# A change to a kernel

A Trainium2 kernel in raw Bass. Each change is traced through the code before it is run; then its result is given, and at the end why.

## The inputs

From the reference program:

~~~python
D_MODEL = 1024
BATCH = 1
SEQ = 128
DEPTH = 1
DEC_BATCH = 1
DEC_SEQ = 1024
PAST_LEN = 128
GRID_W = 64
EPS = 1e-6
NEG_INF = -1e30
NA_HEADS = 6
NA_DIM = 64
NA_WIDTH = NA_HEADS * NA_DIM
NA_ROWS = 8
NA_COLS = 16
NA_QBLOCK = 16
NA_KBLOCK = 32
RPB_ROWS = 2 * NA_ROWS - 1
RPB_COLS = 2 * NA_COLS - 1
CTX_QBLOCK = 128
ML_HEADS = 4
ML_DIM = 96
ML_WIDTH = ML_HEADS * ML_DIM
ML_CHUNK = 64
ML_FORGET_BIAS = 3.0
POOL_WINDOWS = (2, 4, 8, 16)
POOL_GROUPS = 4
POOL_DIM = 64
POOL_WIDTH = POOL_GROUPS * POOL_DIM
MIX_WIDTH = NA_WIDTH + ML_WIDTH + POOL_WIDTH
N_GATE_COLS = 4 * ML_HEADS
IN_COLS = 3 * NA_WIDTH + 4 * ML_WIDTH + N_GATE_COLS + POOL_WIDTH
N_EXPERTS = 16
N_EXPERT_GROUPS = 4
EXPERTS_PER_GROUP = N_EXPERTS // N_EXPERT_GROUPS
TOP_K = 2
D_EXPERT = 512
ADA_DIM = 6 * D_MODEL
kernel_name = 'hybrid_na_mlstm_pool_moe_diffusion_step'
~~~

The reference program's inputs, by name, type and shape:

~~~text
x_prompt: float32 [1, 128, 1024]
x_sample: float32 [1, 1024, 1024]
cache_k_attn: float32 [1, 1, 128, 6, 64]
cache_v_attn: float32 [1, 1, 128, 6, 64]
state_mlstm_C: float32 [1, 1, 2, 4, 96, 96]
state_mlstm_n: float32 [1, 1, 2, 4, 96]
state_mlstm_m: float32 [1, 1, 2, 4]
c: float32 [1, 1024]
c_ctx: float32 [1024]
w_ada: float32 [1, 1024, 6144]
b_ada: float32 [1, 6144]
norm1: float32 [1, 1024]
w_in: float32 [1, 1024, 2960]
b_in: float32 [1, 2960]
rpb: float32 [1, 6, 15, 31]
ml_norm: float32 [1, 384]
w_pool: float32 [1, 4, 64, 64]
pool_scale: float32 [1, 256]
w_out: float32 [1, 1024, 1024]
norm2: float32 [1, 1024]
w_router: float32 [1024, 16]
b_router: float32 [16]
w_gate: float32 [1, 16, 1024, 512]
w_up: float32 [1, 16, 1024, 512]
w_down: float32 [1, 16, 512, 1024]
final_norm: float32 [1024]
~~~

## The kernel

This version passes the check below. Parts that the changes do not touch are left out, as marked.

~~~python
from contextlib import ExitStack
import numpy as np
import concourse.bass as bass
from concourse import mybir
F32 = mybir.dt.float32
U32 = mybir.dt.uint32
I32 = mybir.dt.int32
ALU = mybir.AluOpType
ACT = mybir.ActivationFunctionType
AX = mybir.AxisListType
P = 128
D = 1024
KD = D // P
LAT, CTX = 1024, 128
TOK = LAT + CTX
NT = TOK // P
# ... lines 17 to 19 left out
BANK = 512
SB_COLUMNS = 52992
HEADS, HD = 6, 64
# ... lines 23 to 30 left out
MH, MD = 4, 96
# ... lines 32 to 36 left out
N_GATES = 16
C_QA, C_KA, C_VA = 0, AW, 2 * AW
C_QB = 3 * AW
C_KB, C_VB, C_OB, C_TAIL = C_QB + MW, C_QB + 2 * MW, C_QB + 3 * MW, C_QB + 4 * MW
TAIL = N_GATES + PW
NE, EG, EPG, DF = 16, 4, 4, 512
# ... lines 43 to 47 left out
MAX_CHUNKS = (2 * TOK - NE) // CHUNK + NE
MIN_CHUNKS = 2 * TOK // CHUNK
CHUNKS = MAX_CHUNKS + 2
# ... lines 51 to 54 left out
        self.engine, self.sem, self.n = engine, sem, 0
# ... lines 56 to 61 left out
    def link(self, instruction):
        self.add(instruction)
        self.settle()
# ... lines 65 to 67 left out
    def take(self, shape, rows=P):
        n = int(np.prod(shape))
        a = self.tensor[0:rows, self.at:self.at + n]
        self.at += n
        self.high = max(self.high, self.at)
        assert self.at <= self.columns, (self.at, self.columns)
        if len(shape) == 2:
            a = a.rearrange("p (a b) -> p a b", a=shape[0])
        if len(shape) == 3:
            a = a.rearrange("p (a b c) -> p a b c", a=shape[0], b=shape[1])
        return a
def bc(ap, shape):
    return ap.to_broadcast(list(shape))
def program(nc, x_all, cache_k, cache_v, state_C, state_n, state_m, c_both, w_ada, b_ada, norm1, w_in, b_in,
            rpb_pad, ml_norm, w_pool, pool_scale, w_out, norm2, w_router, b_router, w_gate, w_up, w_down,
            final_norm, k_ident, k_upper, k_sel, k_scanmask, k_reset, k_winmask, k_band, k_chunk_ids, k_token_ids,
            y_all, out_k, out_v, out_C, out_n, out_m):
    ctx = ExitStack()
    with ctx, nc.allow_non_contiguous_dma(reason="biases, states and modulation inputs as columns"):
        sb = ctx.enter_context(nc.sbuf_tensor("sb", [P, SB_COLUMNS], F32))
        ps = ctx.enter_context(nc.psum_tensor("ps", [P, 8 * BANK], F32))
        ar = Arena(sb, SB_COLUMNS)
        def sem(name):
            return ctx.enter_context(nc.semaphore(name))
        def bank(n, cols=BANK, at=0):
            return ps[:, n * BANK + at:n * BANK + at + cols]
# ... lines 94 to 96 left out
        slot_token = nc.dram_tensor("slot_token", [SLOTS, 1], I32, kind="Internal").ap()
        slot_y = nc.dram_tensor("slot_y", [SLOTS, D], F32, kind="Internal").ap()
        ident = ar.take([P])
        gate = [ar.take([NT]) for _ in range(2)]
        slot = [ar.take([NT]) for _ in range(2)]
        chunk_tab = ar.take([2 * CHUNKS + 1 + NE]).bitcast(I32)
        tile_of, code_of = (chunk_tab[:, n * CHUNKS:(n + 1) * CHUNKS] for n in range(2))
        n_chunks, last_chunk = chunk_tab[:, 2 * CHUNKS:2 * CHUNKS + 1], chunk_tab[:, 2 * CHUNKS + 1:]
        ss2, ln2, y2, t2 = (ar.take([NT]) for _ in range(4))
        ysb = ar.take([NT * MH])
        const_ready = sem("const_ready")
        zero_ready = sem("zero_ready")
        slots_zeroed = sem("slots_zeroed")
        out_stored = sem("out_stored")
        stored = [0]
        ar.columns -= NT * MW
        og = sb[:, ar.columns:ar.columns + NT * MW].rearrange("p (t n) -> p t n", t=NT)
        start_h = ar.at
        ar.take([KD, TOK])
        mark_h = ar.at
        x_res = ar.take([NT, D])
        ss, lnv, y0, nt1 = (ar.take([NT]) for _ in range(4))
        sq_junk = ar.take([D])
        cc = ar.take([2, KD])
        ce = ar.take([2, KD])
        ada = [ar.take([KD, BANK]) for _ in range(2)]
        brow = ar.take([6 * D])
        nrow = ar.take([2, D])
# ... lines 125 to 135 left out
        squares, mean_ready, guess_ready = sem("n1_squares"), sem("n1_mean"), sem("n1_guess")
        MOD_BLOCKS, EARLY_BLOCKS, AHEAD = 6 * D // BANK, 2 * D // BANK, 2
        ada_src = w_ada.rearrange("(k p) n -> p k n", p=P)
        def load_ada(sp, n):
            if n >= 2:
                sp.wait_ge(mod_mm, n - 1)
            sp.dma_start(ada[n % 2], ada_src[:, :, n * BANK:(n + 1) * BANK]).then_inc(ada_loaded[n % 2], 16)
# ... lines 143 to 150 left out
        def read_ada(dve, n):
            dve.wait_ge(mod_mm, n + 1)
            cols_n = slice(n * BANK, (n + 1) * BANK)
            nc.vector.tensor_tensor(mrow[0:2, cols_n], bank(2 + n % 2)[0:2], brow[0:2, cols_n], ALU.add).then_inc(mod_evac, 1)
        def scale_ada(part, v):
            row = mrow[0:2, part * D:(part + 1) * D]
            nc.vector.scalar_tensor_tensor(out=row, in0=row, scalar=1.0, in1=nrow[0:2, v],
                                           op0=ALU.add, op1=ALU.mult).then_inc(mod_ready, 1)
        def newton(st, y, t, ms):
            st.link(nc.vector.tensor_tensor(t, y, y, ALU.mult))
            st.link(nc.vector.scalar_tensor_tensor(out=t, in0=t, scalar=-0.5, in1=ms, op0=ALU.mult, op1=ALU.mult))
            st.link(nc.vector.scalar_tensor_tensor(out=y, in0=t, scalar=1.5, in1=y, op0=ALU.add, op1=ALU.mult))
        with nc.Block() as block:
            @block.sync
            def _(sp):
                for v in range(2):
                    sp.dma_start(cc[:, v, :], c_both[v].rearrange("(k p) -> p k", p=P)).then_inc(c_ready, 16)
                sp.dma_start(brow[0:2], bass.AP(b_ada.tensor, 0, [[0, 2], [1, 6 * D]])).then_inc(c_ready, 16)
                for v, n in enumerate((norm1, norm2)):
                    sp.dma_start(nrow[0:2, v], bass.AP(n.tensor, 0, [[0, 2], [1, D]])).then_inc(c_ready, 16)
                for n in range(EARLY_BLOCKS + AHEAD):
                    load_ada(sp, n)
                sp.wait_ge(mod_ready, 1)
                sp.dma_start(mod_rows[:, 0:2 * D], mrow[0:2, 0:2 * D]).then_inc(mod_stored, 16)
                sp.wait_ge(mod_stored, 16)
            @block.scalar
            def _(act):
                st = Steps(act, act_mod)
                act.dma_start(ident, k_ident).then_inc(const_ready, 16)
                act.wait_ge(c_ready, 16 * 5)
                nc.scalar.activation(ce, cc, ACT.Exp, scale=-1.0).then_inc(silu_exp, 1)
# ... lines 182 to 186 left out
                for t in range(NT):
                    if t:
                        st.settle()
                    st.add(nc.scalar.activation(sq_junk, x_res[:, t, :], ACT.Square, accum_out=ss[:, t:t + 1]))
                st.settle()
                nc.scalar.activation(sq_junk[:, 0:1], ss[:, 0:1], ACT.Square).then_inc(squares, 1)
                act.wait_ge(mean_ready, 1)
                st.link(nc.scalar.activation(lnv, ss, ACT.Ln))
                nc.scalar.activation(y0, lnv, ACT.Exp, scale=-0.5).then_inc(guess_ready, 1)
                act.wait_ge(const_ready, 16)
            @block.vector
            def _(dve):
                st = Steps(dve, dve_mod)
                dve.wait_ge(silu_exp, 1)
                st.link(nc.vector.tensor_scalar(ce, ce, 1.0, None, ALU.add))
                st.link(nc.vector.reciprocal(ce, ce))
# ... lines 203 to 208 left out
                nc.vector.tensor_scalar(ss, ss, 1.0 / D, EPS, ALU.mult, ALU.add).then_inc(mean_ready, 1)
                dve.wait_ge(guess_ready, 1)
                newton(st, y0, nt1, ss)
            @block.tensor
            def _(pe):
                pe.wait_ge(silu_done, 1)
                for n in range(EARLY_BLOCKS):
                    multiply_ada(pe, n)
        def mod_row(part):
            return bass.AP(mod_rows.tensor, part * D, [[0, P], [6 * D, 2], [1, D]])
        def side(t):
            return 1 if t == CTX_TILE else 0
# ... lines 221 to 223 left out
        def norm_stage(tag, x, rinv, rows_of, nat, outT, sp_more=None, pe_more=None, dve_more=None, dve_last=None, pool_more=None, pe_first=None, dve_first=None, rows=None):
# ... lines 225 to 234 left out
            with nc.Block() as block:
                @block.sync
                def _(sp):
                    if not rows:
                        load_rows_of((scale_row, shift_row), rows_of, sp, row_loaded)
                    if sp_more:
                        sp_more(sp)
                @block.scalar
                def _(act):
                    for t in range(NT):
                        act.wait_ge(turned, t + 1)
                        for half in range(2):
                            ins = nc.scalar.activation(
                                outT[:, 4 * half:4 * half + 4, t * P:(t + 1) * P],
                                bank(4 * (t % 2) + half).rearrange("p (k t) -> p k t", k=4), ACT.Copy)
                        ins.then_inc(copied, 1)
                @block.gpsimd
                def _(pool):
                    if pool_more:
                        pool_more(pool, nat_ready)
# ... lines 255 to 290 left out
        def rest_sp(sp):
            for n in range(FROM, MOD_BLOCKS):
                load_ada(sp, n)
            sp.dma_start(rpb_rows, bass.AP(rpb_pad.tensor, 0, [[PADW, HEADS * RPB_R], [0, GRID_W], [1, PADW]])).then_inc(mod_stored, 16)
# ... lines 295 to 317 left out
        ar.at = mark_h
# ... lines 319 to 348 left out
        with nc.Block() as block:
            @block.sync
            def _(sp):
                src = w_in.rearrange("(k p) n -> p k n", p=P)
                sp.dma_start(mln, bass.AP(ml_norm.tensor, 0, [[0, P], [1, MW]])).then_inc(bias_loaded, 16)
                sp.dma_start(bias_a, b_in[0:2 * AW].rearrange("(b p) -> p b", p=P)).then_inc(bias_loaded, 16)
                sp.dma_start(bias_b[0:MD], b_in[C_QB:C_QB + 2 * MW].rearrange("(b p) -> p b", p=MD)).then_inc(bias_loaded, 16)
                for c0, at in ofs.items():
                    n = TAIL if c0 == C_TAIL else MW
                    sp.dma_start(bias_row[:, at:at + n], bass.AP(b_in.tensor, c0, [[0, P], [1, n]])).then_inc(bias_loaded, 16)
# ... lines 359 to 386 left out
            def _(pool):
                nc.gpsimd.memset(zero_tile, 0.0).then_inc(zero_ready, 1)
                nc.gpsimd.memset(qaT, 0.0).then_inc(sig_in, 1)
                nc.gpsimd.memset(vb, 1.0).then_inc(sig_in, 1)
                nc.gpsimd.memset(gi, 0.0).then_inc(sig_in, 1)
                nc.gpsimd.memset(gf, 0.0).then_inc(sig_in, 1)
                pool.wait_ge(zero_ready, 1)
                pool.dma_start(slot_token.rearrange("(p c) o -> p (c o)", p=P), zero_tile[:, 0:N_SLOT_TILES].bitcast(I32)).then_inc(slots_zeroed, 16)
                with pool.Fori(MIN_TILES, N_SLOT_TILES) as j:
                    pool.dma_start(slot_y[bass.ds(j * P, P), :], zero_tile).then_inc(slots_zeroed, 16)
                pool.wait_ge(slots_zeroed, 16 * (1 + N_SLOT_TILES - MIN_TILES))
            @block.scalar
            def _(act):
                act.wait_ge(proj_evac, last_of[1] + 1)
                nc.scalar.activation(og, og, ACT.Exp, scale=-1.0).then_inc(sig_exp, 1)
            @block.vector
            def _(dve):
# ... lines 404 to 406 left out
                for i, (g, b, m, t0, tn) in enumerate(units):
# ... lines 408 to 410 left out
                    if groups[g][0] == "T":
                        if c0 < C_VA:
                            dst, bias = (qaT if c0 == C_QA else kaT), bias_a[:, (c0 // P) + b:(c0 // P) + b + 1]
                            scale = HD ** -0.5 if c0 == C_QA else 1.0
                        else:
                            col = (0 if c0 == C_QB else MH) + b
                            dst, bias = (qbT if c0 == C_QB else kbT), bias_b[0:MD, col:col + 1]
                            scale = float(MD) ** -0.5 if c0 == C_QB else 1.0
                        if c0 == C_QA:
                            for half in range(2):
                                rows = slice(HD * half, HD * half + HD)
                                ins = nc.vector.tensor_scalar(qaT[rows, 2 * b + half, t0:t0 + tn], p[rows, 0:tn], bias[rows],
                                                              scale, ALU.add, ALU.mult)
                        else:
                            ins = nc.vector.tensor_scalar(dst[0:m, b, t0:t0 + tn], p[0:m, 0:tn], bias, scale, ALU.add, ALU.mult)
                    else:
                        row = bias_row[:, ofs[c0]:ofs[c0] + m]
                        if c0 == C_VA:
                            ins = nc.vector.tensor_tensor(va[:, b, :], p[:, 0:m], row, ALU.add)
                        elif c0 == C_VB:
                            ins = nc.vector.tensor_tensor(vb[:, b, :, 0:MD], p[:, 0:m].rearrange("p (h d) -> p h d", h=MH),
                                                          row.rearrange("p (h d) -> p h d", h=MH), ALU.add)
                        elif c0 == C_OB:
                            ins = nc.vector.tensor_tensor(og[:, b, :], p[:, 0:m], row, ALU.add)
                        else:
# ... lines 436 to 440 left out
                            ins = nc.vector.tensor_tensor(pin[:, b, :], p[:, N_GATES:TAIL], row[:, N_GATES:TAIL], ALU.add)
                    ins.then_inc(proj_evac, 1)
# ... lines 443 to 449 left out
        ar.at = start_h
        mix = ar.take([NT, D])
        ar.at = after_proj
# ... lines 453 to 464 left out
        def load_table(sp, h):
            for half in range(2):
                for s0, n, dr in ((0, EDGE_SLOTS, 1 - half), (EDGE_SLOTS, INNER_ROWS, 3 - half)):
                    src = bass.AP(rpb_rows.tensor, (h * RPB_R + dr) * GRID_W * PADW + GRID_W - 1,
                                  [[PADW - 1, GRID_W], [GRID_W * PADW, n], [1, GRID_W]])
                    sp.dma_start(tab[h % 2][GRID_W * half:GRID_W * (half + 1), s0:s0 + n, :], src).then_inc(tab_in[h % 2], 16)
# ... lines 471 to 480 left out
        with nc.Block() as block:
            @block.sync
            def _(sp):
                sp.dma_start(band, k_band).then_inc(pool_in, 16)
                sp.dma_start(wp[0:PD], w_pool.rearrange("g c e -> c g e")).then_inc(pool_in, 16)
                sp.dma_start(ps_row, bass.AP(pool_scale.tensor, 0, [[0, P], [1, PW]])).then_inc(pool_in, 16)
                sp.dma_start(ck, cache_k).then_inc(att_in, 16)
                sp.dma_start(cv, cache_v).then_inc(att_in, 16)
                sp.dma_start(winmask, k_winmask).then_inc(att_in, 16)
                load_table(sp, 0)
# ... lines 491 to 513 left out
            def _(act):
                for t in range(NT):
                    act.wait_ge(pool_mm, t + 1)
                    if t >= 2:
                        act.wait_ge(pool_y, t - 1)
                    nc.scalar.activation(pT[t % 2][0:PD], bank(t % 2)[0:PD].rearrange("p (g t) -> p g t", g=PG),
                                         ACT.Copy).then_inc(pool_cp, 1)
            @block.vector
            def _(dve):
                for t in range(NT):
                    dve.wait_ge(pool_y, t + 1)
                    nc.vector.tensor_tensor(mix[:, t, AW + MW:D], bank(2 + t % 2)[:, 0:PW], ps_row, ALU.mult).then_inc(pool_out, 1)
        ar.at = mark
        ar.at = after_attention_in
        SW_ = INNER_ROWS * GRID_W + P
        sc = [ar.take([SW_]) for _ in range(2)]
        ar.at = after_proj
# ... lines 531 to 534 left out
        ar.at = att_high
# ... lines 536 to 550 left out
        with nc.Block() as block:
# ... lines 552 to 565 left out
            def _(pool):
                pool.wait_ge(att_in, 48)
                for h in range(HEADS):
                    pool.wait_ge(tab_in[h % 2], 64 * (h // 2 + 1))
                    nc.gpsimd.tensor_tensor(tab[h % 2], tab[h % 2], winmask, ALU.add).then_inc(tab_ready, 1)
# ... lines 571 to 575 left out
            def _(pe):
# ... lines 577 to 583 left out
                def score(i):
# ... lines 585 to 596 left out
                    nc.tensor.matmul(bank(base + 1)[:, n - BANK:n - BANK + P], q, ckT[:, h // 2, :], start=True, stop=True).then_inc(s_mm, 1)
# ... lines 598 to 629 left out
            def _(act):
                for i, u in enumerate(att):
# ... lines 632 to 641 left out
                    nc.scalar.activation(pt[i % 2][:, 0:c, :], bank(4)[:, 0:c * P].rearrange("p (j t) -> p j t", j=c), ACT.Copy).then_inc(p_cp_act, 1)
            @block.vector
            def _(dve):
# ... lines 645 to 648 left out
                def bias_and_max(i):
# ... lines 650 to 658 left out
                    if n:
                        ins = nc.vector.tensor_tensor_reduce(
# ... lines 661 to 692 left out
        ar.at = after_mlstm_in
# ... lines 694 to 700 left out
        ar.columns = ar_top.at
# ... lines 702 to 710 left out
        with nc.Block() as block:
            @block.sync
            def _(sp):
                sp.dma_start(selm, k_sel).then_inc(g_in, 16)
                sp.dma_start(reset[0:64], k_reset).then_inc(g_in, 16)
                sp.wait_ge(ml_gates, 1)
                for way in range(2):
                    sp.dma_start(m0[32 * way:32 * way + MH], state_m[way, :, None]).then_inc(g_in, 16)
                sp.wait_ge(ml_gates, 8)
                sp.dma_start(out_m[0, :, None], mT[0:MH, TOK - 1:TOK]).then_inc(out_stored, 16)
                sp.dma_start(out_m[1, :, None], mT[32:32 + MH, LAT:LAT + 1]).then_inc(out_stored, 16)
                stored[0] += 32
                sp.wait_ge(out_stored, stored[0])
# ... lines 724 to 757 left out
            def _(act):
# ... lines 759 to 761 left out
                nc.scalar.activation(w1[0:64], w1[0:64], ACT.Ln, bias=1.0).then_inc(f_exp, 1)
                for h in range(MH):
                    act.wait_ge(kq_mm, h + 1)
                    nc.scalar.activation(sw[:, h], ps[:, 4 * (h % 2) * BANK:4 * (h % 2) * BANK + TOK].rearrange("p (c t) -> p c t", c=NT),
                                         ACT.Copy).then_inc(kq_cp, 1)
                for t in range(NT):
                    act.wait_ge(kn_turned, t + 1)
                    nc.scalar.activation(knat[:, t, :], bank(3 + 4 * (t % 2))[:, 0:MW], ACT.Copy).then_inc(kn_cp, 1)
                act.wait_ge(a_rdy, 1)
                nc.scalar.activation(w1[0:64], w1[0:64], ACT.Exp).then_inc(e_rdy, 1)
                nc.scalar.activation(w2[0:64], w2[0:64], ACT.Exp).then_inc(e_rdy, 1)
                nc.scalar.activation(gfT[0:64], mT[0:64], ACT.Exp, scale=-1.0).then_inc(e_rdy, 1)
            @block.vector
            def _(dve):
# ... lines 776 to 779 left out
                nc.vector.tensor_copy(giT[0:64], ps[0:64, 0:TOK]).then_inc(g_copied, 1)
                nc.vector.tensor_copy(gfT[0:64], ps[0:64, 4 * BANK:4 * BANK + TOK]).then_inc(g_copied, 1)
# ... lines 782 to 818 left out
        ar.at = keep
# ... lines 820 to 830 left out
        with nc.Block() as block:
            @block.sync
            def _(sp):
                sp.dma_start(scanmask, k_scanmask).then_inc(sm_in, 16)
                for way in range(2):
                    sp.dma_start(cs[0:MD, MH * way:MH * way + MH, 0:MD], state_C[way].rearrange("h d e -> d h e")).then_inc(c_in, 16)
                    sp.dma_start(cs[0:MD, MH * way:MH * way + MH, MD], state_n[way].rearrange("h d -> d h")).then_inc(c_in, 16)
            @block.gpsimd
            def _(pool):
                pool.wait_ge(sm_in, 16)
                for n, r in enumerate(row_order):
                    way, h = divmod(r, MH)
                    if n >= 2:
                        pool.wait_ge(ew_add, n - 1)
                    nc.gpsimd.tensor_tensor(am[n % 2], bc(scanmask[:, way:way + 1, :], (P, NT, P)),
                                            bc(cols[:, :, 0, 32 * way + h:32 * way + h + 1], (P, NT, P)), ALU.add).then_inc(am_rdy, 1)
            @block.tensor
            def _(pe):
                for n, r in enumerate(row_order):
                    if n >= 2:
                        pe.wait_ge(ew_add, n - 1)
                    for t0, tn in ((0, 512), (512, 512), (1024, 128)):
                        at = 4 * (n % 2) * BANK + t0
                        last = nc.tensor.matmul(ps[:, at:at + tn], selm[:, r, :], r1[:, t0:t0 + tn], start=True, stop=True)
                    last.then_inc(bc_mm, 1)
            @block.scalar
            def _(act):
                for n in range(8):
                    act.wait_ge(ew_add, n + 1)
                    nc.scalar.activation(ew[n % 2], ew[n % 2], ACT.Exp).then_inc(ew_exp, 1)
            @block.vector
            def _(dve):
# ... lines 863 to 870 left out
                for n, r in enumerate(row_order):
# ... lines 872 to 877 left out
        ar.at = keep_s
# ... lines 879 to 886 left out
        wo_at = max(ar.at + NT * MH * 3, mark_h + 2 * NT * D + 4 * D)
        assert wo_at + KD * BANK <= ar.columns
        wo = [sb[:, wo_at + n * KD * BANK:wo_at + (n + 1) * KD * BANK].rearrange("p (k n) -> p k n", k=KD) for n in range(2)]
        wo_src = w_out.rearrange("(k p) n -> p k n", p=P)
        wo_in = [sem("wo_in0"), sem("wo_in1")]
        ssb, lnb, tb = (ar.take([NT * MH]) for _ in range(3))
        sc_mm, sc_used, c_new, hb_mean, hb_guess, hb_sq, c_ctx_rdy, kw_rdy = (sem(n) for n in (
            "scan_mm", "scan_used", "state_new", "hb_mean", "hb_guess", "hb_squares", "ctx_state_ready", "keys_weighted"))
        dve_scan, act_scan = sem("dve_scan"), sem("act_scan")
        order = [(CTX_TILE, 0), (CTX_TILE, 1)]
        for c in range(8):
            order += [(c, 0), (7 - c, 1)]
        hb = mix[:, :, AW:AW + MW]
        def whole_after(t):
            return 1 + max(i for i, (u, _) in enumerate(order) if u == t)
        with nc.Block() as block:
            @block.sync
            def _(sp):
                sp.dma_start(wo[0], wo_src[:, :, 0:BANK]).then_inc(wo_in[0], 16)
                sp.wait_ge(c_ctx_rdy, 2)
                for way in range(2):
                    sp.dma_start(out_C[way].rearrange("h d e -> d h e"), cctx[0:MD, MH * way:MH * way + MH, 0:MD]).then_inc(out_stored, 16)
                    sp.dma_start(out_n[way].rearrange("h d -> d h"), cctx[0:MD, MH * way:MH * way + MH, MD]).then_inc(out_stored, 16)
                stored[0] += 64
                sp.wait_ge(out_stored, stored[0])
            @block.gpsimd
            def _(pool):
                for i, (t, way) in enumerate(order):
                    if i >= KW_RING:
                        pool.wait_ge(sc_mm, i - KW_RING + 1)
                    nc.gpsimd.tensor_tensor(kw[i % KW_RING].rearrange("p (h d) -> p h d", h=MH),
                                            knat[:, t, :].rearrange("p (h d) -> p h d", h=MH),
                                            bc(cols[:, t, 3, 32 * way:32 * way + MH][:, :, None], (P, MH, MD)), ALU.mult).then_inc(kw_rdy, 1)
            @block.tensor
            def _(pe):
                pe.wait_ge(c_in, 64)
                for i, (t, way) in enumerate(order):
# ... lines 924 to 936 left out
            def _(act):
                st = Steps(act, act_scan)
                for t in sorted(range(NT), key=whole_after):
                    act.wait_ge(sc_used, whole_after(t))
                    for h in range(MH):
                        st.link(nc.scalar.activation(sq, hb[:, t, h * MD:(h + 1) * MD], ACT.Square, accum_out=ssb[:, MH * t + h:MH * t + h + 1]))
                nc.scalar.activation(sq[:, 0:1], ssb[:, 0:1], ACT.Square).then_inc(hb_sq, 1)
                act.wait_ge(hb_mean, 1)
                st.link(nc.scalar.activation(lnb, ssb, ACT.Ln))
                nc.scalar.activation(ysb, lnb, ACT.Exp, scale=-0.5).then_inc(hb_guess, 1)
            @block.vector
            def _(dve):
                st = Steps(dve, dve_scan)
                dve.wait_ge(c_in, 64)
                p4 = lambda n, rows=P: bank(n)[0:rows, 0:MH * MA].rearrange("p (h e) -> p h e", h=MH)
                for i, (t, way) in enumerate(order):
# ... lines 953 to 967 left out
                    st.link(nc.vector.reciprocal(dn, dn))
# ... lines 969 to 974 left out
                        nc.vector.tensor_tensor(dst, dst, num[:, :, 0:MD], ALU.add).then_inc(sc_used, 1)
                dve.wait_ge(sc_used, len(order))
                dve.wait_ge(hb_sq, 1)
                nc.vector.tensor_scalar(ssb, ssb, 1.0 / MD, EPS, ALU.mult, ALU.add).then_inc(hb_mean, 1)
                dve.wait_ge(hb_guess, 1)
                st.link(nc.vector.tensor_tensor(tb, ysb, ysb, ALU.mult))
                st.link(nc.vector.scalar_tensor_tensor(out=tb, in0=tb, scalar=-0.5, in1=ssb, op0=ALU.mult, op1=ALU.mult))
                st.link(nc.vector.scalar_tensor_tensor(out=ysb, in0=tb, scalar=1.5, in1=ysb, op0=ALU.add, op1=ALU.mult))
        ar.at = mark_h
        ar.columns = SB_COLUMNS - NT * MW
        x1 = ar.take([NT, D])
        h2 = ar.take([NT, D])
        after_x1 = ar.at
        n2_rows = (ar.take([2, D]), ar.take([2, D]))
        after_rows = ar.at
        ar.at = wo_at + 2 * KD * BANK
# ... lines 991 to 997 left out
        sq2, mean2, guess2 = sem("n2_squares"), sem("n2_mean"), sem("n2_guess")
        with nc.Block() as block:
            @block.sync
            def _(sp):
                sp.dma_start(wo[1], wo_src[:, :, BANK:2 * BANK]).then_inc(wo_in[1], 16)
                sp.dma_start(g1, mod_row(2)).then_inc(o_in, 16)
                sp.wait_ge(wo_in[1], 16)
                for t in range(NT):
                    sp.dma_start(x1[:, t, :], x_all[t * P:(t + 1) * P, :]).then_inc(ox_in, 16)
                load_rows_of(n2_rows, (3, 4), sp, n2_rows_in)
            @block.tensor
            def _(pe):
# ... lines 1010 to 1018 left out
                for t in range(NT):
# ... lines 1020 to 1024 left out
                    for half in range(2):
                        if t == 0:
                            pe.wait_ge(wo_in[half], 16)
# ... lines 1028 to 1032 left out
            def _(act):
                st = Steps(act, act_o)
                def square(t):
# ... lines 1036 to 1038 left out
                    st.add(nc.scalar.activation(sq_junk, x1[:, t, :], ACT.Square, accum_out=ss2[:, t:t + 1]))
                for t in range(NT):
# ... lines 1041 to 1043 left out
                    for half in range(2):
                        ins = nc.scalar.activation(mt[t % 2][:, 4 * half:4 * half + 4, :], bank(2 * (t % 2) + half).rearrange("p (k t) -> p k t", k=4), ACT.Copy)
                    ins.then_inc(o_cp, 1)
                    if t:
                        square(t - 1)
                square(NT - 1)
                st.settle()
                nc.scalar.activation(sq_junk[:, 0:1], ss2[:, 0:1], ACT.Square).then_inc(sq2, 1)
                act.wait_ge(mean2, 1)
                st.link(nc.scalar.activation(ln2, ss2, ACT.Ln))
                nc.scalar.activation(y2, ln2, ACT.Exp, scale=-0.5).then_inc(guess2, 1)
            @block.vector
            def _(dve):
                st = Steps(dve, dve_o)
                def norm_gate(t):
                    h4 = hb[:, t, :].rearrange("p (h d) -> p h d", h=MH)
                    st.link(nc.vector.tensor_tensor(h4, h4, bc(ysb[:, MH * t:MH * t + MH][:, :, None], (P, MH, MD)), ALU.mult))
# ... lines 1061 to 1065 left out
                for t in range(NT):
# ... lines 1067 to 1069 left out
                    for half in range(2):
                        hs = slice(half * BANK, (half + 1) * BANK)
                        st.link(nc.vector.tensor_tensor(h2[:, t, hs], bank(4 + 2 * (t % 2) + half), g1[:, side(t), hs], ALU.mult))
                        nc.vector.tensor_tensor(x1[:, t, hs], x1[:, t, hs], h2[:, t, hs], ALU.add).then_inc(o_add, 1)
                dve.wait_ge(sq2, 1)
                nc.vector.tensor_scalar(ss2, ss2, 1.0 / D, EPS, ALU.mult, ALU.add).then_inc(mean2, 1)
                dve.wait_ge(guess2, 1)
                newton(st, y2, t2, ss2)
        ar.at = after_rows
        h2T = mix.rearrange("p t d -> p (t d)").rearrange("p (k t) -> p k t", k=KD)
        wr = ar.take([KD, NE])
        lgT = ar.take([TOK])
        lgT_mm, lgT_cp = sem("logits_mm"), sem("logits_copied")
        def router_dve(dve):
# ... lines 1084 to 1089 stand in the diff
        half_cols = 3 * KD * DF
        halves = sb[:, moe_w:moe_w + 2 * half_cols].rearrange("p (s n) -> p s n", s=2)
        w_even, w_odd = halves[:, 1, :], halves[:, 0, :]
        gu_ld, d_ld = [sem(f"gate_up_in{s}") for s in range(2)], [sem(f"down_in{s}") for s in range(2)]
        def load_gate_up(sp, dst, e, s):
            for n, w in enumerate((w_gate, w_up)):
                sp.dma_start(dst[:, n * KD * DF:(n + 1) * KD * DF].rearrange("p (k f) -> p k f", k=KD),
                             w[e].rearrange("(k p) n -> p k n", p=P)).then_inc(gu_ld[s], 16)
        def load_down(sp, dst, e, s):
            for n in range(2):
# ... lines 1100 to 1105 stand in the diff
            sp.dma_start(w_odd[:, half_cols - 8:half_cols - 4], k_ident[:, 0:4]).then_inc(gu_ld[1], 16)
            sp.dma_start(w_odd[:, half_cols - 4:half_cols], k_ident[:, 0:4]).then_inc(d_ld[1], 16)
        def router_pe(pe, t, copied):
            if t == 0:
                pe.wait_ge(wr_in, 16)
            for t0, t1 in ((0, 4), (4, 8), (8, 9)):
                if t == min(t1, NT - 1):
                    pe.wait_ge(copied, t1)
                    n = (t1 - t0) * P
                    for k in range(KD):
                        last = nc.tensor.matmul(bank((2, 3, 6)[t0 // 4])[0:NE, 0:n], wr[:, k, :],
                                                h2T[:, k, t0 * P:t1 * P], start=(k == 0), stop=(k == KD - 1))
                    last.then_inc(lgT_mm, 1)
            if t == NT - 1:
                pe.wait_ge(lgT_cp, 3)
                for u in range(NT):
                    last = nc.tensor.transpose(bank(7)[:, u * NE:(u + 1) * NE], lgT[0:NE, u * P:(u + 1) * P], ident[0:NE, 0:NE])
# ... lines 1123 to 1125 left out
            for t in range(NT):
                pool.wait_ge(nat_ready, t + 1)
                pool.dma_start(h2_rows[t * P:(t + 1) * P, :], h2[:, t, :]).then_inc(h2_stored, 16)
# ... lines 1129 to 1136 stand in the diff
        gs, gr = ar.take([NT * EG]), ar.take([NT * EG])
        gcmp = ar.take([NT * EG * EG])
        base_ = ar.take([NT, NE])
        tot = ar.take([NT, NE])
        cnt, ntl, cum, off = (ar.take([NE]) for _ in range(4))
        s12, rden = ar.take([3, NT]), ar.take([NT])
        nch, cumch, start_ch, tile_base, pair_base = (ar.take([NE]) for _ in range(5))
# ... lines 1144 to 1158 stand in the diff
                pe.wait_ge(both_rdy, 1)
                nc.tensor.matmul(bank(1)[:, 0:NEt], upper, both, start=True, stop=True)
                nc.tensor.matmul(bank(3)[:, 0:NEt], ones, both, start=True, stop=True).then_inc(pos_mm, 1)
            @block.scalar
            def _(act):
                act.wait_ge(r_mm, 1)
                nc.scalar.activation(lg, bank(7)[:, 0:NEt], ACT.Exp, scale=-1.0).then_inc(r_exp, 1)
            @block.gpsimd
            def _(pool):
                pool.wait_ge(slot_rdy, 1)
                for t in range(NT):
                    for n in range(2):
                        pool.indirect_dma_start(slot_token, bass.IndirectOffsetOnAxis(slot[n].bitcast(U32)[:, t:t + 1], 0),
                                                tok_ids[:, t:t + 1], None).then_inc(scattered, 16)
                pool.wait_ge(scattered, 16 * 2 * NT)
                pool.wait_ge(h2_stored, 16 * NT)
            @block.vector
            def _(dve):
                st = Steps(dve, dve_r)
# ... lines 1178 to 1182 left out
                dve.wait_ge(r_in, 64)
                dve.wait_ge(r_exp, 1)
# ... lines 1185 to 1210 left out
                v.tensor_tensor(both, oh1, oh2, ALU.add).then_inc(both_rdy, 1)
                dve.wait_ge(pos_mm, 1)
# ... lines 1213 to 1230 left out
                nc.vector.memset(ones[:, 0:1], 1.0).then_inc(slot_rdy, 1)
# ... lines 1232 to 1241 left out
                dve.wait_ge(slot_rdy, 1)
# ... lines 1243 to 1266 left out
        ar.at = after_x1 - NT * D
        ar.at = start_h
# ... lines 1269 to 1274 left out
        ar.at = mark_h + NT * D
        g2 = ar.take([2, D])
# ... lines 1277 to 1295 left out
        with nc.Block() as block:
            @block.sync
            def _(sp):
# ... lines 1299 to 1301 left out
                sp.dma_start(g2, mod_row(5)).then_inc(f_in, 16)
                sp.dma_start(fn, bass.AP(final_norm.tensor, 0, [[0, P], [1, D]])).then_inc(f_in, 16)
# ... lines 1304 to 1312 left out
            def _(pool):
                def load_ids(i, tile):
                    for s in range(2):
                        pool.dma_start(row_ids[:, s:s + 1], slot_token[bass.ds((tile + s) * P, P), :]).then_inc(ids_ld, 16)
                    pool.wait_ge(ids_ld, 32 * i + 32)
                def load_rows():
                    for s in range(2):
                        pool.indirect_dma_start(xs[s], None, h2_rows, bass.IndirectOffsetOnAxis(row_ids[:, s:s + 1].bitcast(U32), 0)).then_inc(x_ld, 16)
                def store_y(n, tile):
                    for s in range(2):
                        pool.wait_ge(y_rdy[s], n)
                        pool.dma_start(slot_y[bass.ds((tile + s) * P, P), :], yo[s]).then_inc(y_st[s], 16)
# ... lines 1325 to 1343 left out
            def _(pe):
# ... lines 1345 to 1354 left out
                def chunk(i, first, w, cols_n, n_even, n_odd):
                    pe.wait_ge(gu_ld[0], n_even * 32)
                    pe.wait_ge(gu_ld[1], n_odd * 32 + 16)
# ... lines 1358 to 1368 left out
                    pe.wait_ge(d_ld[0], n_even * 32)
                    pe.wait_ge(d_ld[1], n_odd * 32 + 16)
# ... lines 1371 to 1420 left out
            def _(act):
                def copy_x(i):
                    act.wait_ge(x_turned, i + 1)
                    for s in range(2):
                        for half in range(2):
                            ins = nc.scalar.activation(xT[:, 4 * half:4 * half + 4, s * P:(s + 1) * P],
                                                       bank(4 + 2 * s + half).rearrange("p (k t) -> p k t", k=4), ACT.Copy)
                        ins.then_inc(x_cp, 1)
                def turn(i, first):
                    for f in range(KF):
# ... lines 1431 to 1433 left out
                        nc.scalar.activation(ge[f % 2], bank(f % 2)[:, 0:CHUNK], ACT.Exp, scale=-1.0).then_inc(g_exp, 1)
# ... lines 1435 to 1438 left out
                    for half in range(2):
                        ins = nc.scalar.activation(yo[1][:, half * BANK:(half + 1) * BANK], bank(6 + half), ACT.Copy)
                    ins.then_inc(y_rdy[1], 1)
# ... lines 1442 to 1444 left out
            def _(dve):
                def silu(i, f, first):
                    j = 4 * i + f
                    g, up = bank(f % 2)[:, 0:CHUNK], bank(f % 2)[:, CHUNK:2 * CHUNK]
                    def link(ins, n):
                        ins.then_inc(g_dve, 1)
                        dve.wait_ge(g_dve, 3 * j + n)
# ... lines 1452 to 1458 left out
                def turn(i, first):
# ... lines 1460 to 1470 left out
                    for half in range(2):
                        ins = nc.vector.tensor_copy(yo[0][:, half * BANK:(half + 1) * BANK], bank(4 + half))
                    ins.then_inc(y_rdy[0], 1)
                over_chunks(dve, turn)
        ar.at = after_x1
        assert mark_h + NT * D + 3 * D <= ar.at
# ... lines 1477 to 1490 stand in the diff
                    sp.wait_ge(z_out, t + 1)
                    sp.dma_start(y_all[t * P:(t + 1) * P, :], z[t % 2]).then_inc(y_stored[t % 2], 16)
                for s in range(2):
                    sp.wait_ge(y_stored[s], 16 * ((NT + 1 - s) // 2))
                sp.wait_ge(out_stored, stored[0])
            @block.gpsimd
# ... lines 1497 to 1516 stand in the diff
                        b = slice(t - BATCH + 1, t + 1)
                        nc.scalar.activation(junk[:, 0:1], fs[:, 0, t:t + 1], ACT.Square).then_inc(z_sq, 1)
                        act.wait_ge(z_mean, t // BATCH + 1)
                        st.link(nc.scalar.activation(fs[:, 1, b], fs[:, 0, b], ACT.Ln))
                        nc.scalar.activation(fs[:, 2, b], fs[:, 1, b], ACT.Exp, scale=-0.5).then_inc(z_guess, 1)
            @block.vector
            def _(dve):
# ... lines 1524 to 1533 stand in the diff
                    dve.wait_ge(z_sq, n + 1)
                    v.tensor_scalar(fs[:, 0, b], fs[:, 0, b], 1.0 / D, EPS, ALU.mult, ALU.add).then_inc(z_mean, 1)
                def finish(n):
                    b = slice(BATCH * n, BATCH * (n + 1))
                    dve.wait_ge(z_guess, n + 1)
                    newton(st, fs[:, 2, b], fs[:, 3, b], fs[:, 0, b])
                    for t in range(BATCH * n, BATCH * (n + 1)):
                        if t >= 2:
                            dve.wait_ge(y_stored[t % 2], 16 * (t // 2))
                        v.scalar_tensor_tensor(out=z[t % 2], in0=x1[:, t, :], scalar=fs[:, 2, t:t + 1], in1=fn, op0=ALU.mult, op1=ALU.mult).then_inc(z_out, 1)
# ... lines 1544 to 1554 left out
def constants():
    f = np.float32
    ident = np.eye(P, dtype=f)
    upper = np.triu(np.ones((P, P), f), 1)
# ... lines 1559 to 1592 left out
def kernel(**inputs):
# ... lines 1594 to 1596 left out
    ins = {
# ... lines 1598 to 1619 left out
~~~

## The check

Each version is built for the chip and then run in the instruction-level simulator with its race detector on. The run must end, and the outputs must be finite and agree with the reference within bounds. A version can fail by a data race, a semaphore race, a deadlock, NaN or inf, wrong values, a read of memory that it has not written, or a refusal by the build. The simulator fills memory that was never written with NaN and refuses most reads of bytes that still belong to an earlier tile. The race detector takes semaphore waits and drains, with what follows from them, as order. Queue order serves between TensorE's matmuls and transposes, except in the row-tile case below; on another engine it does not order a compute instruction's write after an earlier compute instruction's read, whatever the distance. It also counts as data races, when nothing orders them, two engines on one PSUM bank and 32-partition quadrant, reads included; two matmuls from different row tiles of one tiling mode into one bank and quadrant; and two Pool instructions in which different Q7 cores both read or both write the same 16 partitions, the cores being counted from each operand's start partition. A wait on an engine's compute instruction covers its earlier compute instructions. Most reads of SBUF or PSUM bytes last written under another tensor's name are refused, padding included.

## Change 1, to the kernel above

~~~diff
--- before.py
+++ after.py
@@ -1084,6 +1084,9 @@
             for n, (t0, t1) in enumerate(((0, 4), (4, 8), (8, 9))):
                 dve.wait_ge(lgT_mm, n + 1)
                 nc.vector.tensor_copy(lgT[0:NE, t0 * P:t1 * P], bank((2, 3, 6)[n])[0:NE, 0:(t1 - t0) * P]).then_inc(lgT_cp, 1)
+        upper, ones = ar.take([P]), ar.take([P])
+        brr, cids, tok_f, tok_ids = ar.take([NE]), ar.take([CHUNKS]), ar.take([NT]), ar.take([NT]).bitcast(I32)
+        r_in = sem("router_in")
         router_mark = ar.at
         wr_in, r_mm, moe_w = sem("router_weights_in"), sem("router_mm"), SB_COLUMNS - 2 * 3 * KD * DF
         assert moe_w + 3 * KD * DF >= ar.at + 4 * D
@@ -1100,6 +1103,10 @@
                 sp.dma_start(dst[:, (2 * KD + n * KD // 2) * DF:(2 * KD + (n + 1) * KD // 2) * DF].rearrange("p (k f) -> p k f", k=KF // 2),
                              w_down[e].rearrange("(k p) n -> p k n", p=P)[:, n * KF // 2:(n + 1) * KF // 2]).then_inc(d_ld[s], 16)
         def router_sp(sp):
+            sp.dma_start(upper, k_upper).then_inc(r_in, 16)
+            sp.dma_start(brr, bass.AP(b_router.tensor, 0, [[0, P], [1, NE]])).then_inc(r_in, 16)
+            sp.dma_start(cids, bass.AP(k_chunk_ids.tensor, 0, [[0, P], [1, CHUNKS]])).then_inc(r_in, 16)
+            sp.dma_start(tok_f, k_token_ids).then_inc(r_in, 16)
             sp.dma_start(wr, w_router.rearrange("(k p) n -> p k n", p=P)).then_inc(wr_in, 16)
             load_gate_up(sp, w_even, 0, 0)
             load_down(sp, w_even, 0, 0)
@@ -1129,8 +1136,6 @@
         norm_stage("n2_", x1, y2, (3, 4), h2, h2T, router_sp, router_pe, dve_last=router_dve, pool_more=store_h2,
                    rows=(n2_rows, n2_rows_in))
         ar.at = router_mark
-        upper, ones = ar.take([P]), ar.take([P])
-        brr, cids, tok_f, tok_ids = ar.take([NE]), ar.take([CHUNKS]), ar.take([NT]), ar.take([NT]).bitcast(I32)
         NEt = NT * NE
         lg, sco, sel, cmpb = ar.take([NEt]), ar.take([NEt]), ar.take([NEt]), ar.take([NEt * EPG])
         rank, oh1, oh2, tmp, both, sl = (ar.take([NEt]) for _ in range(6))
@@ -1144,15 +1149,9 @@
         ended, begun, picked = (ar.take([CHUNKS, NE]) for _ in range(3))
         cf, ef, valid = (ar.take([CHUNKS]) for _ in range(3))
         assert ar.at <= moe_w + half_cols
-        r_in, r_exp, both_rdy, pos_mm, slot_rdy, scattered, dve_r = (sem(n) for n in (
-            "router_in", "router_exp", "picked", "position_mm", "slot_ready", "scattered", "dve_router"))
+        r_exp, both_rdy, pos_mm, slot_rdy, scattered, dve_r = (sem(n) for n in (
+            "router_exp", "picked", "position_mm", "slot_ready", "scattered", "dve_router"))
         with nc.Block() as block:
-            @block.sync
-            def _(sp):
-                sp.dma_start(upper, k_upper).then_inc(r_in, 16)
-                sp.dma_start(brr, bass.AP(b_router.tensor, 0, [[0, P], [1, NE]])).then_inc(r_in, 16)
-                sp.dma_start(cids, bass.AP(k_chunk_ids.tensor, 0, [[0, P], [1, CHUNKS]])).then_inc(r_in, 16)
-                sp.dma_start(tok_f, k_token_ids).then_inc(r_in, 16)
             @block.tensor
             def _(pe):
                 pe.wait_ge(r_in, 64)
@@ -1477,14 +1476,34 @@
         Y_RING = 6
         BATCH = 3
         ya, yb = ([ar.take([D]) for _ in range(Y_RING)] for _ in range(2))
+        yg = [ar.take([D]) for _ in range(2)]
         z = [ar.take([D]) for _ in range(2)]
         junk = ar.take([D])
         fs = ar.take([4, NT])
-        ya_scaled, z_rdy, z_sq, z_mean, z_guess, z_out, dve_f, act_f = (sem(n) for n in (
-            "first_rows_gated", "z_ready", "z_squares", "z_mean", "z_guess", "z_out", "dve_final", "act_final"))
+        diag_rdy, mixed, z_rdy, z_sq, z_mean, z_guess, z_out, dve_f, act_f = (sem(n) for n in (
+            "gate_diagonals_ready", "rows_mixed", "z_ready", "z_squares", "z_mean", "z_guess", "z_out", "dve_final", "act_final"))
         y_in = [sem(f"rows_in{s}") for s in range(Y_RING)]
         y_stored = [sem("y_out0"), sem("y_out1")]
+        diag = [ar.take([2, P]) for _ in range(2)]
+        def gate_diagonals(act, t):
+            if t >= 2:
+                act.wait_ge(mixed, t - 1)
+            for n in range(2):
+                ins = nc.scalar.activation(diag[t % 2][:, n, :], ident, ACT.Copy, scale=gate[n][:, t:t + 1])
+            ins.then_inc(diag_rdy, 1)
         with nc.Block() as block:
+            @block.tensor
+            def _(pe):
+                for t in range(NT):
+                    pe.wait_ge(diag_rdy, t + 1)
+                    pe.wait_ge(y_in[t % Y_RING], 32 * (t // Y_RING + 1))
+                    if t >= 2:
+                        pe.wait_ge(z_rdy, t - 1)
+                    for half in range(2):
+                        for n, y in enumerate((ya, yb)):
+                            last = nc.tensor.matmul(bank(2 * (t % 2) + half), diag[t % 2][:, n, :], y[t % Y_RING][:, half * BANK:(half + 1) * BANK],
+                                                    start=(n == 0), stop=(n == 1))
+                    last.then_inc(mixed, 1)
             @block.sync
             def _(sp):
                 for t in range(NT):
@@ -1497,20 +1516,17 @@
             def _(pool):
                 for t in range(NT):
                     if t >= Y_RING:
-                        pool.wait_ge(z_rdy, t - Y_RING + 1)
+                        pool.wait_ge(mixed, t - Y_RING + 1)
                     for n, y in enumerate((ya, yb)):
                         pool.indirect_dma_start(y[t % Y_RING], None, slot_y, bass.IndirectOffsetOnAxis(slot[n].bitcast(U32)[:, t:t + 1], 0)).then_inc(y_in[t % Y_RING], 16)
             @block.scalar
             def _(act):
                 st = Steps(act, act_f)
-                def gate_first(t):
-                    act.wait_ge(y_in[t % Y_RING], 32 * (t // Y_RING + 1))
-                    nc.scalar.activation(ya[t % Y_RING], ya[t % Y_RING], ACT.Copy, scale=gate[0][:, t:t + 1]).then_inc(ya_scaled, 1)
                 for t in range(2):
-                    gate_first(t)
+                    gate_diagonals(act, t)
                 for t in range(NT):
                     if t + 2 < NT:
-                        gate_first(t + 2)
+                        gate_diagonals(act, t + 2)
                     act.wait_ge(z_rdy, t + 1)
                     st.link(nc.scalar.activation(junk, x1[:, t, :], ACT.Square, accum_out=fs[:, 0, t:t + 1]))
                     if t % BATCH == BATCH - 1:
@@ -1524,10 +1540,11 @@
                 st = Steps(dve, dve_f)
                 v = nc.vector
                 def combine(t):
-                    y = yb[t % Y_RING]
-                    dve.wait_ge(ya_scaled, t + 1)
-                    st.link(v.scalar_tensor_tensor(out=y, in0=y, scalar=gate[1][:, t:t + 1], in1=ya[t % Y_RING], op0=ALU.mult, op1=ALU.add))
-                    st.link(v.tensor_tensor(y, y, g2[:, side(t), :], ALU.mult))
+                    y = yg[t % 2]
+                    dve.wait_ge(mixed, t + 1)
+                    if t >= 2:
+                        dve.wait_ge(z_rdy, t - 1)
+                    st.link(v.tensor_tensor(y, ps[:, 2 * (t % 2) * BANK:2 * (t % 2) * BANK + D], g2[:, side(t), :], ALU.mult))
                     v.tensor_tensor(x1[:, t, :], y, x1[:, t, :], ALU.add).then_inc(z_rdy, 1)
                 def mean(n):
                     b = slice(BATCH * n, BATCH * (n + 1))
~~~

### Trace

1. Hunks in order.
 - 1084: `upper`, `ones`, `brr`, `cids`, `tok_f`, `tok_ids` and the semaphore `r_in` move ahead of `router_mark`.
 - 1100: `router_sp` gains four loads, each adding 16 to `r_in`.
 - 1129: the old allocations go.
 - 1144: `r_in` leaves the later list, and the router block loses its sync part.
 - 1477: `yg` (2×1024), `diag` (2×256), `diag_rdy` and `mixed` are added; a tensor part uses banks 0..3; `ya_scaled` goes.
 - 1497: Pool waits on `mixed`; ACT builds diagonals.
 - 1524: `combine` reads PSUM and writes `yg`.

2. Do the moved tiles shift anything? Before, `router_mark` followed `lgT` and the six tiles began there. Now the six follow `lgT` and `router_mark` follows them. So they keep their addresses, and so does `lg`, taken next after `ar.at = router_mark`. The addresses are unchanged; only the time of the loads changes.

3. What else uses those columns during `norm_stage("n2_", ...)`? The printed calls use x1, h2, `n2_rows` (ending at `after_rows`), `wr`, `lgT`, `h2T` (in `mix`), `w_even`, and eight columns of `w_odd`. With a two-tile CHUNK of 256, CHUNKS is 26 and `chunk_tab` 69 columns. `start_h` is 128+18+18+69+36+36 = 305, `mark_h` 9521, `after_x1` 27953, `after_rows` 32049, and `lgT` ends at 33329. The six take 128+128+16+26+9+9 = 316, to 33645. `moe_w` is 28416, so `w_even` starts at 40704 and the eight columns at 40696. The assert needs 33645+4096 = 37741 ≤ 40704, which holds. Any tile `norm_stage` takes comes after the new mark; its lines 225 to 234 are left out.

4. Can the loads overwrite bytes still read by the output projection? The region lies where `wo[0]` may lie. The `wr` load is issued from the same function, on the far side of the Block's end. `wo` is read by PE matmuls whose results ACT and DVE consume within that block (`o_add`, `sq2`). The new loads sit beside `wr`, in the same block, so the same block boundary separates them from those reads.

5. Does `r_in` still serve? Four DMAs add 64 in all, and `pe.wait_ge(r_in, 64)` and `dve.wait_ge(r_in, 64)` remain. The Trainium skill says that with DMAs sharing a semaphore only the full count shows that all data landed; 64 is the full count. All four tiles have exactly one writer, and `ones` never had a load. The removed sync part contained no waits. A block lacking an engine is not new: the first block prints no gpsimd part, nor does the output projection.

6. Space at the end. From 27953: rings 12×1024 reach 40241, `yg` 42289, `z` 44337, `junk` 45361, `fs` (36) 45397, `diag` (512) 45909. `ar.columns` was set to 52992−3456 = 49536. There are 3627 columns left, that is 14508 bytes per partition, so no refusal here. The new tiles reach further into the old `w_even`; the sync lines of the expert block are left out, but `z` and `junk` already lay in that half before the change.

7. Operands. `nc.scalar.activation(diag..., ident, ACT.Copy, scale=gate[n][:, t:t + 1])` gives diag[p,j] = gate[p] on the diagonal and 0 elsewhere. The removed `gate_first` used the same `[128,1]` scale form. The matmul has a stationary [128,128], a moving [128,512] and an output of one bank of 512 fp32. It computes lhsT.T @ rhs, and a diagonal is its own transpose, so n=0 with `start` and n=1 with `stop` sum gate0·ya + gate1·yb. Each half's group finishes before the next opens, in a different bank. Zeros times finite rows add nothing. The value matches the former `scalar_tensor_tensor`.

8. `combine` reads `ps[:, 2*(t%2)*BANK : ... + D]`, two adjacent banks, with `g2` in SBUF: one PSUM input, as the skill requires of VectorE. A span over several banks is also read by `ps[0:64, 0:TOK]` in the gates block. The fp32 output is SBUF.

9. Bank conflicts. Matmul t=0 uses banks 0,1; t=1 uses 2,3; t=2 returns to 0,1 after `z_rdy` ≥ 1. That increment is on combine(0)'s final add, which follows the linked PSUM read. At t=8 the wait is `z_rdy` ≥ 7, so combine(6) is done. While DVE reads banks for t, PE may write t+1 in the other pair only. `mixed` ≥ t+1 orders the read after the last matmul; PE matmuls complete in program order.

10. `diag` reuse: at t=2 ACT waits `mixed` ≥ 1, so matmuls 0 are finished; at t=8 `mixed` ≥ 7, matmuls 6. The increment sits on the second activation, and a wait covers the first too.

11. Is the gather ring safe now that ACT and DVE no longer touch it? Pool at t=6 waits `mixed` ≥ 1: PE has read slot 0. At t=8 it waits `mixed` ≥ 3. PE waits `y_in[0]` ≥ 32 at t=0 and ≥ 64 at t=6; the second pair of increments cannot begin before the first wait was met, so different increments cannot satisfy it. PE is the sole reader of ya and yb.

12. `yg` reuse: combine(2) writes `yg[0]` after `z_rdy` ≥ 1, hence after combine(0)'s add read it. The add reads `yg` after `st.link`, which settles the multiply. `x1` is read by ACT after `z_rdy` ≥ t+1.

13. Could the new waits close a cycle? ACT in trip t issues diagonal t+2, waiting `mixed` ≥ t+1. Matmul t needs diagonal t (issued earlier), rows t, and `z_rdy` ≥ t−1, already passed by ACT's previous trip, which waited for `z_rdy` ≥ t. So ACT demands nothing new of DVE. Diagonals are issued exactly where `gate_first` stood, so combine(t), though lines 1544 to 1554 are left out, hangs on the same ACT point as before. Trip 0: matmul 0 needs diagonal 0 and `y_in[0]` 32. Trip 6: diagonal 8 needs `mixed` 7. Pool's last trip needs `mixed` 3. No cycle forms.

14. Weighing: no fault was found. The riskiest access is the DVE read of PSUM banks that PE will overwrite two trips later; `pe.wait_ge(z_rdy, t - 1)` with `pe` trailing by two closes it. What remains open is the hidden part of `norm_stage` and of the expert block. The forecast is a pass.

Verdict before the run: it passes the check (chance of passing: 88 in 100).

### Result

The version failed with a data race.

~~~text
RaceCondition: Single-core race (core 0)
WRITE(sb) without proper synchronization with prior op WRITE(sb) that updates gate_up_in1 to 16, but this WRITE only waited on gate_up_in1 >= 0. Both are SDMA packets (numbered per (queue, engine) ring, over the whole run, in the order their producers registered them): prior is packets on HWDGE queue of SP (qSPDynamicHW) engines 0,1,2,3,4,5,6,7,8,9,10,11,12,13,14,15 (#107 on engine 0); current is packets on HWDGE queue of SP (qSPDynamicHW) engines 0,1,2,3,4,5,6,7,8,9,10,11,12,13,14,15 (#112 on engine 0): same ring (engine 0), but no packet from #107 up to (not including) #112 carries DMB or WB [cut]
Prior Instruction I-5534 :  SP DMACopy out=[dt.float32@sb_set+40696:[[52992, 128], [1, 4]]] in=[dt.float32@in_k_ident_set:[[128, 128], [1, 4]]] queue=qSPDynamicHW mode=Copy oob_is_err=True cce_op=AluOpType.bypass single_packet=False ant_dge_precooked=True  update:S[gate_up_in1]+=16
Current Instruction I-6034 :  SP DMACopy out=[dt.float32@sb_set+38656:[[52992, 128], [1024, 2], [1, 1024]]] in=[dt.float32@in_w_down_set+786432:[[1024, 128], [131072, 2], [1, 1024]]] queue=qSPDynamicHW mode=Copy oob_is_err=True cce_op=AluOpType.bypass single_packet=False ant_dge_precooked=True  update:S[down_in1]+=16
~~~

## Trying a fix

Prior I-5534 is the `k_ident` load of `router_sp` into columns 40696..40699, adding to `gu_ld[1]`. Current I-6034 is the second `w_down` load into `w_odd`: 28416 + 20·512 = 38656, and 2·1024 columns reach 40704. Both ride SP's rings, where write follows write unordered. Formerly the `r_in` loads were issued behind both small loads; their 64 showed that those had landed, and the router block's end likely passed that to SP. Hunk 1100 issues them ahead, so `r_in` covers nothing behind it, hence "waited only on gate_up_in1 >= 0". The message is cut after "WB". `d_ld[1]` at 40700..40703 has the same slip. With the loads issued in this order, SP must wait for both 16s before any odd load; the router block is surely ahead of those.

~~~diff
--- before.py
+++ after.py
@@ -1153,4 +1153,8 @@
             "router_exp", "picked", "position_mm", "slot_ready", "scattered", "dve_router"))
         with nc.Block() as block:
+            @block.sync
+            def _(sp):
+                sp.wait_ge(gu_ld[1], 16)
+                sp.wait_ge(d_ld[1], 16)
             @block.tensor
             def _(pe):
~~~

SP now knows that both small writes have landed before the expert block issues an odd weight load, and later increments of `gu_ld[1]` and `d_ld[1]` are ordered after these waits. Each semaphore has received exactly 16 from loads already issued, so neither wait can hang. No tile or count changes, and the early `r_in` loads stay. The remaining risk is a second fault in the new final block or in left-out lines; a pass is likelier. Chance of passing: 86 in 100.

The patched version passed the check.

The pass bears out that the missing order was between the small loads and the odd weight loads, though the message names only the load on `gu_ld[1]`; the patched version was not run on a chip. The patch cures the fault, since SP waits for the very increments that the small writes post. The router block's end again waits behind expert 0's weight loads. That SP "must wait for both 16s" is stricter than the order of the two writes needs: the increment of the later small load lands after the write of the earlier one too, so the wait on `d_ld[1]` covers both writes. The pass does not test either wait alone. The path through the earlier block's end is only "likely".

## Why change 1 failed

The deciding rule is on the Trainium skill's page "DMA: Bandwidth & Descriptors": one queue does not order the writes of two DMAs, and the completion semaphore does. PE's `n_odd * 32 + 16` wait does not hold back SP's load. What protected these lines before the change was that a semaphore increment lands after that engine's earlier writes: the `r_in` loads followed the small ones, so the waits for 64 on PE and DVE also covered the small writes.

On a chip a late small write could corrupt `w_down`; after the intervening router block that is improbable, but nothing in the failing version excludes it (not run).

The trace in hindsight. Step 5 went wrong: "The removed sync part contained no waits." True, but the waits that mattered sit on PE and DVE, `pe.wait_ge(r_in, 64)` and `dve.wait_ge(r_in, 64)`. The step asked only whether they still cover the four loaded tiles, and assumed they covered nothing else. Step 2's "only the time of the loads changes" was the place to ask which earlier SP DMAs those loads completed behind.

The printed code pointed to it, though part of the expert block's sync code is left out: the last two lines of `router_sp` write `w_odd`, no printed SP line of the failing version waits on `gu_ld[1]` or `d_ld[1]`, and `load_down` with the odd half covers columns up to `half_cols`. Step 3 even listed the eight columns at 40696, but never held them against the next load of `w_odd`.

The recounted sums of steps 3 and 6 hold (33645, 40704, 45909), and the PSUM, ring and diagonal steps 7 to 13 agree with the printed code.

To carry over. When a DMA load moves earlier in a queue, list the DMAs it used to follow: a wait on its semaphore may have been the only thing that showed their writes had landed before the same bytes are loaded again.
